# A change to a kernel

A Trainium2 kernel in raw Bass. Each change is traced through the code before it is run; then its result is given, and at the end why.

## The inputs

From the reference program:

~~~python
D_MODEL = 1024
BATCH = 1
SEQ = 256
DEPTH = 1
PLE_DIM = 256
RMS_EPS = 1e-6
A_HEAD_DIM = 64
A_HEADS = D_MODEL // 128
A_WIDTH = A_HEADS * A_HEAD_DIM
MOBA_BLOCK = 256
MOBA_TOPK = 3
Q_CHUNK = 16
REL_BUCKETS = 32
REL_MAX_EXACT = REL_BUCKETS // 2
REL_MAX_DIST = 128
B_HEAD_DIM = 64
B_HEADS = D_MODEL // 128
B_WIDTH = B_HEADS * B_HEAD_DIM
DECAY_RANK = 64
ICLR_RANK = 64
GN_EPS = 64e-5
A_COLS = 4 * A_WIDTH
RW_COLS = 4 * B_WIDTH + DECAY_RANK + ICLR_RANK
IN_COLS = A_COLS + RW_COLS + 2 * D_MODEL
DEPTH_2 = 2
MLA_HEADS = 4
QK_NOPE = 128
QK_ROPE = 64
V_HEAD = 128
Q_RANK = 384
KV_RANK = 256
ROPE_THETA = 10000.0
Q_BLOCK = 128
HG_HEADS = 4
HG_KEY = 128
HG_VAL = 128
HG_CHUNK = 64
MLA_WIDTH = MLA_HEADS * V_HEAD
HG_WIDTH = HG_HEADS * HG_VAL
HG_FDIM = HG_HEADS * HG_KEY
MIX_WIDTH = MLA_WIDTH + HG_WIDTH
IN_COLS_2 = Q_RANK + KV_RANK + QK_ROPE + 2 * HG_FDIM + 2 * HG_WIDTH
DENSE_FF = 2816
N_EXPERTS = 8
TOP_K = 2
EXPERT_FF = 3584
N_DENSE = (DEPTH_2 + 1) // 2
def setup_inputs(seed=0):
    out = dict(first_inputs(seed))
    for name, value in second_inputs(seed + 1).items():
        if name != "x":
            out[name + "_2"] = value
    return out
def setup_inputs(seed=0):
    import zlib
    import numpy as np
    out = dict(_drawn_inputs(seed))
    spreads = {}
    factors = {'ln_x_b': 2.746,
     'mix_norm_2': 3.002,
     'q_a_norm_2': 8.0,
     'kv_a_norm_2': 5.475,
     'hg_out_norm_2': 4.654,
     'ffn_norm_2': 8.0,
     'hg_lower_bounds_2': 3.458}
    for name, (base, spread) in spreads.items():
        noise = np.random.default_rng([zlib.crc32(name.encode()), seed]).standard_normal(out[name].shape)
        drawn = base * np.exp(spread * noise) if base else spread * noise
        out[name] = __import__('jax').numpy.asarray(drawn.astype(out[name].dtype))
    for name, factor in factors.items():
        out[name] = (out[name] * factor).astype(out[name].dtype)
    return out
~~~

## The kernel

This version passes the check below. Parts that the changes do not touch are left out, as marked.

~~~python
import math
from contextlib import ExitStack
import numpy as np
import concourse.bass as bass
from concourse import mybir
F32 = mybir.dt.float32
I32 = mybir.dt.int32
U32 = mybir.dt.uint32
ALU = mybir.AluOpType
ACT = mybir.ActivationFunctionType
AX = mybir.AxisListType
P = 128
SEQ = 256
NT = SEQ // P
DM = 1024
KD = DM // P
BANK = 512
BANKS = 8
# ... lines 19 to 22 left out
AH, AD = 8, 64
AW = AH * AD
BW = 512
RW = 4 * BW + 128
# ... lines 27 to 45 left out
def constant_squares():
# ... lines 47 to 49 left out
    sq = {
# ... lines 51 to 58 left out
        "carry": (row == P - 1) & (col == 0),
# ... lines 60 to 72 left out
    sq["shift"] = (col == row + 1).astype(np.float32) - (col == row)
# ... lines 74 to 104 left out
    def take(self, *shape):
        n = int(np.prod(shape))
        assert self.at + n <= self.size, (self.at, n, self.size)
        view = self.whole[:, self.at:self.at + n]
        self.at += n
        if len(shape) == 2:
            return view.rearrange("p (a b) -> p a b", b=shape[1])
        if len(shape) == 3:
            return view.rearrange("p (a b c) -> p a b c", b=shape[1], c=shape[2])
        return view
# ... lines 115 to 130 left out
class Core:
    def __init__(self, nc, ctx):
# ... lines 133 to 137 left out
        self.ps = [ctx.enter_context(nc.psum_tensor(f"bank{i}", [P, BANK], F32)) for i in range(BANKS)]
# ... lines 139 to 146 left out
        self.block = None
        self.met = 0
# ... lines 149 to 157 left out
    def add_weights(self, src, tiles, width, slots=SLOTS, slot=None):
        if slot is None:
            slot = min(range(slots), key=lambda i: self.last_in_slot[i])
        chunk = dict(slot=slot, src=src, tiles=tiles, width=width,
# ... lines 162 to 180 left out
class Phase:
    def __init__(self, core, *names):
        self.core, self.names = core, names
    def __enter__(self):
        core, self.sems = self.core, []
# ... lines 186 to 194 left out
        core = self.core
        core.met += 1
        @core.block.tensor
        def _(pe):
            pe.drain().then_inc(core.meeting, 1)
            pe.wait_ge(core.meeting, 4 * core.met)
        @core.block.vector
        def _(dve):
            dve.drain().then_inc(core.meeting, 1)
            dve.wait_ge(core.meeting, 4 * core.met)
        @core.block.scalar
        def _(act):
            act.drain().then_inc(core.meeting, 1)
            act.wait_ge(core.meeting, 4 * core.met)
        @core.block.gpsimd
        def _(pool):
            pool.drain().then_inc(core.meeting, 1)
            pool.wait_ge(core.meeting, 4 * core.met)
            for sem in self.sems:
                pool.sem_clear(sem)
# ... lines 215 to 219 left out
        self.core, self.names = core, names
# ... lines 221 to 227 left out
def wide(ap, n):
    return ap.unsqueeze(1).broadcast_to([ap.shape[0], n, ap.shape[1]])
# ... lines 230 to 233 left out
def gemm(core, lhsT, groups, evacuate, reader, beside=None, beside_vector=None):
    nc, ps = core.nc, core.ps
    items = [(g, c, tt) for g, (_, cols) in enumerate(groups) for c in range(len(cols)) for tt in range(NT)]
    end = max(ch for parts, _ in groups for ch, _, _ in parts) + 1
    with Phase(core, "product_ready", "emptied_by_vector", "emptied_by_scalar", "vector_steps",
# ... lines 239 to 241 left out
        def _(sp):
            core.load_weights(sp, end)
        @block.tensor
        def _(pe):
            first_item, release = 0, False
            for g, (parts, cols) in enumerate(groups):
                mine = [(first_item + n, it) for n, it in enumerate(items[first_item:first_item + NT * len(cols)])]
                for n_part, (ch, k0, tiles) in enumerate(parts):
                    core.wait_weights(pe, ch)
                    w = core.view(ch)
                    for j, (_, c, tt) in mine:
                        c0, width = cols[c]
                        if n_part == 0 and j >= BANKS:
                            who = reader(items[j - BANKS])
                            pe.wait_ge(emptied[who], sum(reader(it) == who for it in items[:j - BANKS + 1]))
                        for kt in range(tiles):
                            mm = pe.matmul(ps[j % BANKS][:, 0:width], lhsT[:, k0 + kt, tt * P:(tt + 1) * P],
                                           w[:, kt, c0:c0 + width], start=(n_part == 0 and kt == 0),
# ... lines 260 to 270 left out
        def _(dve):
            steps = Steps(dve, vector_steps)
            if beside_vector is not None:
                beside_vector(dve, steps)
            for j, it in enumerate(items):
                if reader(it) == "vector":
                    dve.wait_ge(product_ready, j + 1)
                    evacuate(nc.vector, steps, it, ps[j % BANKS]).then_inc(by_vector, 1)
        @block.scalar
        def _(act):
            steps = Steps(act, scalar_steps)
            if beside is not None:
                beside(act)
            for j, it in enumerate(items):
                if reader(it) == "scalar":
                    act.wait_ge(product_ready, j + 1)
                    evacuate(nc.scalar, steps, it, ps[j % BANKS]).then_inc(by_scalar, 1)
    core.consumed = end
def turn(core, pairs, rms=None, keep=None):
    nc, ps = core.nc, core.ps
# ... lines 291 to 297 left out
    blocks = [(i, tt, k0, min(4, src.shape[2] // P - k0)) for i, (src, _, _) in enumerate(pairs)
              for tt in range(NT) for k0 in range(0, src.shape[2] // P, 4)]
    with Phase(core, "squares_summed", "mean_ready", "root_ready", "scale_ready", "rows_scaled", "turned",
               "copied_by_vector", "copied_by_scalar") as (
            block, squares_summed, mean_ready, root_ready, scale_ready, rows_scaled, turned, by_vector, by_scalar):
        on_vector = [gain is not None or j % 2 == 0 for j, (i, _, _, _) in enumerate(blocks)
                     for gain in [pairs[i][2]]]
        @block.sync
        def _(sp):
            core.load_weights(sp, core.consumed)
        @block.tensor
        def _(pe):
            for j, (i, tt, k0, n) in enumerate(blocks):
                if rms:
                    pe.wait_ge(rows_scaled, i * NT + tt + 1)
                if j >= BANKS:
                    v = on_vector[j - BANKS]
                    pe.wait_ge(by_vector if v else by_scalar,
                               sum(1 for o in on_vector[:j - BANKS + 1] if o == v))
                for k in range(n):
                    mm = pe.transpose(ps[j % BANKS][:, k * P:(k + 1) * P],
                                      rows[i][:, tt, (k0 + k) * P:(k0 + k + 1) * P], ident)
                mm.then_inc(turned, 1)
        @block.vector
        def _(dve):
            if rms:
                for i, (src, _, _) in enumerate(pairs):
# ... lines 325 to 335 left out
                for i, (src, _, _) in enumerate(pairs):
# ... lines 337 to 340 left out
            for j, (i, tt, k0, n) in enumerate(blocks):
                if on_vector[j]:
# ... lines 343 to 345 left out
                    got = ps[j % BANKS][:, 0:n * P].rearrange("p (k t) -> p k t", t=P)
# ... lines 347 to 351 left out
        def _(act):
            if rms:
                act.wait_ge(mean_ready, 1)
                nc.scalar.activation(stat[:, 1, :], stat[:, 1, :], ACT.Sqrt).then_inc(root_ready, 1)
            for j, (i, tt, k0, n) in enumerate(blocks):
                if not on_vector[j]:
                    act.wait_ge(turned, j + 1)
                    nc.scalar.copy(pairs[i][1][:, k0:k0 + n, tt * P:(tt + 1) * P],
                                   ps[j % BANKS][:, 0:n * P].rearrange("p (k t) -> p k t", t=P)).then_inc(by_scalar, 1)
    core.main.back(mark)
def attention(core, heads, score_parts, scale, bias_of, v_of, finish, width, bias_in=None):
    nc, ps, ident = core.nc, core.ps, core.ident
# ... lines 364 to 370 left out
    with Phase(core, "scores_ready", "logits_ready", "max_ready", "probs_ready", "probs_turned", "probsT_ready",
# ... lines 372 to 375 left out
        def _(sp):
            core.load_weights(sp, core.consumed)
        @block.tensor
        def _(pe):
            def scores(h):
                if h >= 2:
                    pe.wait_ge(logits_ready, h - 1)
                for tt in range(NT):
                    parts = score_parts(h, tt)
                    for n, (a, b) in enumerate(parts):
# ... lines 386 to 389 left out
            for h in range(heads):
# ... lines 391 to 395 left out
                for n, (tt, kt) in enumerate(blocks):
# ... lines 397 to 430 left out
                   .then_inc(probsT_ready, 1)
                dve.wait_ge(recip_ready, h + 1)
                dve.wait_ge(mixed, h + 1)
                for tt in range(NT):
                    last = finish(dve, h, tt, ps[4 + h % 2][:, tt * width:(tt + 1) * width], recip[:, h, tt:tt + 1])
                last.then_inc(rows_out, 1)
        @block.scalar
        def _(act):
            for h in range(heads):
                act.wait_ge(max_ready, h + 1)
                for tt in range(NT):
                    nc.scalar.activation(logits[h % 2][:, tt, :], logits[h % 2][:, tt, :], ACT.Exp,
                                         bias=neg_max[:, h, tt:tt + 1], accum_out=total[:, h, tt:tt + 1])\
                       .then_inc(probs_ready, 1)
    core.main.back(mark)
def load_squares(core, sp, sem, *names, to=None):
    for n in names:
        i = SQUARES.index(n)
        sp.dma_start(to[n], core.squares[:, i * P:(i + 1) * P]).then_inc(sem, 16)
def rwkv(core, rw, yb, a):
    nc, ps = core.nc, core.ps
    main, scratch = core.main, core.scratch
    outer = (main.at, scratch.at)
    eC = main.take(2 * 4 * 2)
    bonus = main.take(2 * AH)
    names = ("excl", "incl", "same", "low0", "low1", "low2", "low3", "low4", "low5", "up0")
    masks = main.take(2 * P)
    sq = {n: main.take(P) for n in names[2:]}
    sq["excl"], sq["incl"] = masks[:, 0:P], masks[:, P:2 * P]
# ... lines 460 to 508 stand in the diff
    keep = scratch.at
    decay, rate, kk, kp, e_ex = (main.take(NT, BW) for _ in range(5))
    tmp = scratch.take(NT, BW)
    e_in, e_neg = scratch.take(NT, BW), scratch.take(NT, BW)
    params = main.take(5, BW)
    w0, a0, k_k, k_a, r_k = (params[:, i, :] for i in range(5))
    up = scratch.take(BW)
    codesT = main.take(SEQ)
    norm = main.take(3, 2 * BW // CH)
    with Phase(core, "parameters_in", "ups_in", "tanh_ready", "codes_turned", "codesT_ready", "low_rank_ready",
               "shifted_ready", "sigmoid_ready", "decays_summed", "exp_ready", "norm_squared", "norm_ready",
               "vector_steps") as (
            block, parameters_in, ups_in, tanh_ready, codes_turned, codesT_ready, low_rank_ready, shifted_ready,
            sigmoid_ready, decays_summed, exp_ready, norm_squared, norm_ready, vector_steps):
        @block.tensor
        def _(pe):
            pe.wait_ge(tanh_ready, NT)
            for tt in range(NT):
                mm = pe.transpose(ps[0][:, tt * P:(tt + 1) * P], rw[:, tt, 4 * BW:RW], core.ident)
            mm.then_inc(codes_turned, 1)
            pe.wait_ge(codesT_ready, 1)
            pe.wait_ge(ups_in, 32)
            for tt in range(NT):
                pe.matmul(ps[1 + tt][:, :], codesT[0:64, tt * P:(tt + 1) * P], up[0:64, :], start=True, stop=True)\
                  .then_inc(low_rank_ready, 1)
            for tt in range(NT):
                pe.matmul(ps[3 + tt][:, :], codesT[64:128, tt * P:(tt + 1) * P], up[64:128, :], start=True,
                          stop=True).then_inc(low_rank_ready, 1)
            pe.wait_ge(sigmoid_ready, 2)
            for tt in range(NT):
                pe.matmul(ps[5 + tt][:, :], sq["incl"], decay[:, tt, :], start=True, stop=True)
            for tt in range(NT):
                pe.matmul(ps[(7 + tt) % BANKS][:, :], sq["excl"], decay[:, tt, :], start=True, stop=True)
# ... lines 542 to 548 left out
        def _(act):
            act.dma_start(up[0:64, :], a["w_up"][0]).then_inc(ups_in, 16)
            act.dma_start(up[64:128, :], a["a_up"][0]).then_inc(ups_in, 16)
            for i, src in enumerate((a["w0"][0], a["a0"][0], a["k_k"][0], a["k_a"][0],
                                     a["r_k"][0].rearrange("h d -> (h d)"))):
                act.dma_start(params[:, i, :], spread(src, P)).then_inc(parameters_in, 16)
            for tt in range(NT):
                nc.scalar.activation(rw[:, tt, 4 * BW:4 * BW + 64], rw[:, tt, 4 * BW:4 * BW + 64], ACT.Tanh)\
# ... lines 557 to 564 left out
            for tt in range(NT):
                nc.scalar.activation(e_in[:, tt, :], ps[5 + tt][:, :], ACT.Exp, scale=DECAY)
                nc.scalar.activation(e_neg[:, tt, :], ps[5 + tt][:, :], ACT.Exp, scale=-DECAY)
                nc.scalar.activation(e_ex[:, tt, :], ps[(7 + tt) % BANKS][:, :], ACT.Exp, scale=DECAY)
            nc.scalar.activation(eC, ps[1][:, 0:16], ACT.Exp, scale=DECAY).then_inc(exp_ready, 1)
        @block.vector
        def _(dve):
# ... lines 572 to 575 left out
            for n, (dst, bias) in enumerate(((decay, w0), (rate, a0))):
# ... lines 577 to 579 left out
            step(dve.tensor_tensor(tmp, k, wide(k_k, NT), ALU.mult))
# ... lines 581 to 583 left out
            step(dve.tensor_tensor(rt, r, wide(r_k, NT), ALU.mult))
# ... lines 585 to 590 left out
            step(dve.scalar_tensor_tensor(out=kp, in0=rate, scalar=-1.0, in1=wide(k_a, NT), op0=ALU.add, op1=ALU.mult))
# ... lines 592 to 601 left out
    scratch.back(keep)
# ... lines 603 to 607 left out
    bkT = scratch.take(AH, 2 * P)
    xT = main.take(AH, P)
    x = scratch.take(AH, P)
    work = scratch.take(AH, P)
    for tt in range(NT):
        with Phase(core, "zeroed", "turned", "copied_by_vector", "copied_by_scalar", "scored", "masked",
# ... lines 614 to 620 left out
            def _(sp):
                core.load_weights(sp, core.consumed)
            @block.gpsimd
            def _(pool):
                pool.memset(bk[64:128, :, 0, :, :].rearrange("p n two t -> p n (two t)"), 0.0).then_inc(zeroed, 1)
                pool.memset(bk[0:64, :, 1, :, :].rearrange("p n two t -> p n (two t)"), 0.0).then_inc(zeroed, 1)
            @block.tensor
            def _(pe):
                for n, src in enumerate((at, rt, bt, kt)):
# ... lines 630 to 667 left out
            def _(act):
                act.wait_ge(turned, 2)
                nc.scalar.copy(ar[:, :, 1, :], ps[1][:, :].rearrange("p (n t) -> p n t", t=P)).then_inc(by_scalar, 1)
                act.wait_ge(turned, 4)
                for par in range(2):
                    rows = slice(64 * par, 64 * par + 64)
                    nc.scalar.copy(bk[rows, :, par, 1, :], ps[3][rows, :].rearrange("p (n t) -> p n t", t=P))\
                      .then_inc(by_scalar, 1)
            @block.vector
            def _(dve):
# ... lines 678 to 681 left out
                for par in range(2):
                    rows = slice(64 * par, 64 * par + 64)
# ... lines 684 to 692 left out
                for g in range(2):
                    heads = slice(4 * g, 4 * g + 4)
                    dve.wait_ge(lower_ready, g + 1)
                    step(dve.tensor_tensor(x[:, heads, :], ps[g][:, :].rearrange("p (n t) -> p n t", t=P),
                                           wide(sq["low0"], 4), ALU.mult))
                    step(dve.tensor_tensor(x[:, heads, :], x[:, heads, :], wide(core.ident, 4), ALU.add))
                    step(dve.tensor_tensor(xT[:, heads, :], scores[:, heads, 0:P], wide(sq["up0"], 4), ALU.mult))
                    dve.tensor_tensor(xT[:, heads, :], xT[:, heads, :], wide(core.ident, 4), ALU.add)\
                       .then_inc(inverse_ready, 1)
                for n in range(1, 6):
                    for g in range(2):
                        dve.wait_ge(first_product, 2 * (n - 1) + g + 1)
                        dve.tensor_tensor(work[:, 4 * g:4 * g + 4, :], ps[2 + g][:, :].rearrange("p (n t) -> p n t", t=P),
                                          wide(sq[f"low{n}"], 4), ALU.mult).then_inc(first_masked, 1)
                    for g in range(2):
                        heads = slice(4 * g, 4 * g + 4)
# ... lines 709 to 722 left out
        with Phase(core, "zeroed", "values_split", "state_ready", "right_side", "right_copied", "read_state",
# ... lines 724 to 728 left out
            def _(sp):
                core.load_weights(sp, core.consumed)
            @block.gpsimd
            def _(pool):
                for c in range(2):
                    other = slice(64 * (1 - c), 64 * (1 - c) + 64)
                    own = slice(64 * c, 64 * c + 64)
                    pool.memset(u_of[c][other, :], 0.0).then_inc(zeroed, 1)
                    pool.memset(v_of[c][other, :], 0.0).then_inc(values_split, 1)
                    pool.tensor_copy(v_of[c][own, :], v[own, tt, :]).then_inc(values_split, 1)
            @block.tensor
            def _(pe):
                for c in range(2):
# ... lines 742 to 763 left out
                    for pair in range(4):
                        cols = slice(pair * P, (pair + 1) * P)
                        pe.matmul(ps[3][:, cols], kt[:, tt, cols], v_of[c][:, cols], start=True, stop=False)
                        mm = pe.matmul(ps[3][:, cols], bt[:, tt, cols], u_of[c][:, cols], start=False, stop=True)
                    mm.then_inc(gained, 1)
                    pe.wait_ge(solution_whole, c + 1)
                for h in range(AH):
                    cols = slice(h * 64, (h + 1) * 64)
                    pe.matmul(ps[5][:, cols], scores[:, h, 3 * P:4 * P], v[:, tt, cols], start=True, stop=False)
                    mm = pe.matmul(ps[5][:, cols], scores[:, h, P:2 * P], u_all[:, cols], start=False, stop=True)
                mm.then_inc(parts_ready, 1)
            @block.scalar
            def _(act):
                for c in range(2):
                    own = slice(64 * c, 64 * c + 64)
                    act.wait_ge(right_side, c + 1)
                    nc.scalar.copy(rhs, ps[c][:, :]).then_inc(right_copied, 1)
                    act.wait_ge(read_state, c + 1)
                    nc.scalar.copy(carried[own, :], ps[4 + 2 * c][own, :]).then_inc(parts_copied, 1)
                    act.wait_ge(solved, c + 1)
                    act.wait_ge(solution_split, c + 1)
                    nc.scalar.copy(u_all[own, :], ps[2][own, :]).then_inc(solution_whole, 1)
            @block.vector
            def _(dve):
# ... lines 788 to 792 left out
                for c in range(2):
                    own = slice(64 * c, 64 * c + 64)
# ... lines 795 to 797 left out
                    step(dve.tensor_tensor(fall, wide(sq["same"], 4), tall(eC[:, i:i + 7:2], P), ALU.mult))
# ... lines 799 to 806 left out
    scratch.back(keep)
    ln = main.take(2, BW)
    stat = main.take(4, 2 * AH)
    sqr = scratch.take(NT, BW)
    gate = scratch.take(NT, BW)
    extra = scratch.take(NT, BW)
    by_head = lambda t: t.rearrange("p t (h d) -> p (t h) d", d=64)
    with Phase(core, "norms_in", "var_ready", "root_ready", "gate_ready", "bonus_ready", "vector_steps") as (
            block, norms_in, var_ready, root_ready, gate_ready, bonus_ready, vector_steps):
        @block.sync
        def _(sp):
            core.load_weights(sp, core.consumed)
        @block.scalar
        def _(act):
            act.dma_start(ln[:, 0, :], spread(a["ln_x_w"][0], P)).then_inc(norms_in, 16)
            act.dma_start(ln[:, 1, :], spread(a["ln_x_b"][0], P)).then_inc(norms_in, 16)
            act.wait_ge(var_ready, 1)
            nc.scalar.activation(stat[:, 2, :], stat[:, 1, :], ACT.Sqrt).then_inc(root_ready, 1)
            nc.scalar.activation(gate, z, ACT.Silu).then_inc(gate_ready, 1)
        @block.gpsimd
        def _(pool):
            pool.tensor_tensor(extra.rearrange("p t (h d) -> p t h d", d=64),
                               v.rearrange("p t (h d) -> p t h d", d=64),
                               bonus.rearrange("p (t h) -> p t h", t=NT).unsqueeze(3).broadcast_to([P, NT, AH, 64]),
                               ALU.mult).then_inc(bonus_ready, 1)
        @block.vector
        def _(dve):
# ... lines 834 to 836 left out
            step(dve.tensor_tensor(by_head(y), by_head(y), tall(stat[:, 0, :], 64), ALU.subtract))
# ... lines 838 to 844 left out
            step(dve.tensor_tensor(y, y, wide(ln[:, 0, :], NT), ALU.mult))
            step(dve.tensor_tensor(y, y, wide(ln[:, 1, :], NT), ALU.add))
# ... lines 847 to 851 left out
    scratch.back(outer[1])
def begin(core, a, rows, gains, sources):
    nc, ps, h, uT = core.nc, core.ps, core.h, core.uT
# ... lines 855 to 858 left out
    scaled = core.main.take(NT, DM)
    stat = core.main.take(3, NT)
    core.lines = line = nc.dram_tensor("bias_lines", (AH, P * BANK + BANK), F32, kind="Internal").ap()
    blocks = [(tt, k0) for tt in range(NT) for k0 in (0, 4)]
    gain = gains["g_pre"]
    with Phase(core, "table_in", "marking_in", "last_row", "table_wide", "rows_ready", "rows_copied", "vector_steps",
# ... lines 865 to 868 left out
        def _(sp):
            for tt in range(NT):
                sp.dma_start(h[:, tt, :], a["x"][0, tt * P:(tt + 1) * P, :]).then_inc(core.rows_in, 16)
            load_squares(core, sp, core.ident_in, "ident", to=dict(ident=core.ident))
# ... lines 873 to 882 left out
            load_squares(core, sp, core.later_in, "before", "ones", to=dict(before=core.before, ones=core.ones))
            core.later = 16 * (1 + len(gains) - 1 + 2)
        @block.gpsimd
        def _(pool):
            pool.memset(table, 1.0).then_inc(last_row, 1)
        @block.tensor
        def _(pe):
# ... lines 890 to 898 left out
            for j, (tt, k0) in enumerate(blocks):
                pe.wait_ge(rows_scaled, tt + 1)
                for k in range(k0, k0 + 4):
                    mm = pe.transpose(ps[j][:, (k - k0) * P:(k - k0 + 1) * P], scaled[:, tt, k * P:(k + 1) * P], core.ident)
# ... lines 903 to 905 left out
        def _(dve):
# ... lines 907 to 910 left out
            for tt in range(NT):
                last = dve.tensor_tensor_reduce(scaled[:, tt, :], h[:, tt, :], h[:, tt, :], 1.0 / DM, 0.0, ALU.mult,
# ... lines 913 to 917 left out
            for tt in range(NT):
                dve.tensor_scalar(scaled[:, tt, :], h[:, tt, :], stat[:, 2, tt:tt + 1], None, ALU.mult)\
                   .then_inc(rows_scaled, 1)
            dve.wait_ge(core.ident_in, 32)
            for j, (tt, k0) in enumerate(blocks):
# ... lines 923 to 926 left out
        def _(act):
# ... lines 928 to 936 left out
            for g in range(2):
                heads = slice(4 * g, 4 * g + 4)
# ... lines 939 to 942 left out
def angles(core, dve, step):
# ... lines 944 to 946 left out
    step(dve.tensor_tensor(angle, tall(core.pos, ROPE // 2), wide(core.inv, NT), ALU.mult))
# ... lines 948 to 957 left out
def read_bias(core, act, bias):
    for n, out in enumerate((core.cos, core.sin)):
# ... lines 960 to 963 left out
    for tt in range(NT):
# ... lines 965 to 967 left out
def rotate(core, q, proj, turned_rows):
# ... lines 969 to 974 left out
    with Phase(core, "vector_steps", "pool_steps") as (block, vector_steps, pool_steps):
        @block.sync
        def _(sp):
            core.load_weights(sp, core.consumed)
        @block.vector
        def _(dve):
            step = Steps(dve, vector_steps)
            dve.tensor_copy(heads(both, 5)[:, :, 0:HM, :], heads(q, HM)[:, :, :, NOPE:NOPE + ROPE])
            step(dve.tensor_copy(both[:, :, 4 * ROPE:5 * ROPE], proj[:, :, 640:704]))
            x1, x2 = heads(both, 5)[:, :, :, 0:32], heads(both, 5)[:, :, :, 32:64]
            out = heads(turned_rows, 6)
            dve.tensor_tensor(heads(t[0], 5), x1, spin(cos), ALU.mult)
            dve.tensor_tensor(heads(t[1], 5), x2, spin(sin), ALU.mult)
            dve.tensor_tensor(heads(t[2], 5), x1, spin(sin), ALU.mult)
            step(dve.tensor_tensor(heads(t[3], 5), x2, spin(cos), ALU.mult))
            dve.tensor_tensor(out[:, :, 0:5, 0:32], heads(t[0], 5), heads(t[1], 5), ALU.subtract)
            step(dve.tensor_tensor(out[:, :, 0:5, 32:64], heads(t[2], 5), heads(t[3], 5), ALU.add))
            step(dve.tensor_copy(out[:, :, 5, :], out[:, :, 4, :]))
    core.main.back(mark)
def hgrn(core, proj, mix, layer, a):
    nc, ps = core.nc, core.ps
# ... lines 996 to 1001 left out
    with Phase(core, "spread_ready", "bound_ready", "sigmoids", "clamped", "logs", "vector_steps") as (
            block, spread_ready, bound_ready, sigmoids, clamped, logs, vector_steps):
        @block.sync
        def _(sp):
            core.load_weights(sp, core.consumed)
        @block.scalar
        def _(act):
            nc.scalar.activation(q, hq, ACT.Sigmoid).then_inc(sigmoids, 1)
            nc.scalar.activation(lf, hf, ACT.Sigmoid).then_inc(sigmoids, 1)
            nc.scalar.activation(k, hf, ACT.Sigmoid, scale=-1.0).then_inc(sigmoids, 1)
            nc.scalar.activation(gate, hg, ACT.Sigmoid).then_inc(sigmoids, 1)
            if layer:
                act.wait_ge(spread_ready, 1)
                nc.scalar.activation(low[:, 0, :], low[:, 0, :], ACT.Sigmoid).then_inc(bound_ready, 1)
            act.wait_ge(clamped, 2)
            nc.scalar.activation(lf, lf, ACT.Ln).then_inc(logs, 1)
            nc.scalar.activation(hf, hf, ACT.Ln).then_inc(logs, 1)
        @block.vector
        def _(dve):
            step = Steps(dve, vector_steps)
            if layer:
                dve.tensor_tensor(low[:, 0, :], low[:, 1, :], low[:, 0, :], ALU.subtract).then_inc(spread_ready, 1)
# ... lines 1024 to 1026 left out
                step(dve.tensor_tensor(lf, lf, wide(low[:, 1, :], NT), ALU.mult))
                step(dve.tensor_tensor(lf, lf, wide(low[:, 0, :], NT), ALU.add))
                step(dve.tensor_tensor(k, k, wide(low[:, 1, :], NT), ALU.mult))
# ... lines 1030 to 1049 left out
    with Phase(core, "sums_ready", "falls_ready", "sides_ready", "scores_ready", "picked", "values_ready",
# ... lines 1051 to 1054 left out
        def _(sp):
            core.load_weights(sp, core.consumed)
        @block.tensor
        def _(pe):
# ... lines 1059 to 1073 left out
            for n in range(n_levels):
# ... lines 1075 to 1080 left out
                for tt in range(NT if n < LEVELS else 1):
                    for h in range(HH):
                        cols = slice(h * P, (h + 1) * P)
                        right = side[:, tt, cols] if n < LEVELS else side[:, 1, cols]
                        mm = pe.matmul(ps[4 + 2 * ((n + 1) % 2) + tt][:, cols], side[:, tt, cols], right,
# ... lines 1086 to 1088 left out
            for tt in range(NT):
                for h in range(HH):
                    cols = slice(h * P, (h + 1) * P)
                    if tt:
                        pe.matmul(ps[tt][:, cols], cross[:, cols], hi[:, 0, cols], start=True, stop=False)
                    mm = pe.matmul(ps[tt][:, cols], att[:, tt, cols], hi[:, tt, cols], start=(tt == 0), stop=True)
            mm.then_inc(values_ready, 1)
        @block.scalar
        def _(act):
            for n in range(n_levels):
                act.wait_ge(sums_ready, n + 1)
                if n >= 2:
                    act.wait_ge(sides_ready, n - 1)
                for tt in range(NT):
                    nc.scalar.activation(e[n % 2][:, tt, :], ps[2 * (n % 2) + tt][:, :], ACT.Exp).then_inc(falls_ready, 1)
            act.wait_ge(mean_ready, 1)
            nc.scalar.activation(rms[:, 1, :], rms[:, 0, :], ACT.Sqrt).then_inc(root_ready, 1)
        @block.vector
        def _(dve):
            step = Steps(dve, vector_steps)
            def pick(n):
                dve.wait_ge(scores_ready, n + 1)
                for tt in range(NT):
                    got = ps[4 + 2 * (n % 2) + tt][:, :].rearrange("p (h t) -> p h t", h=HH)
                    into = att[:, tt, :].rearrange("p (h t) -> p h t", h=HH)
                    if n == 0:
                        last = dve.tensor_tensor(into, got, wide(core.ident, HH), ALU.mult)
                    elif n <= LEVELS:
                        last = dve.copy_predicated(into, wide(sq[f"pick{n - 1}"], HH).bitcast(I32), got)
# ... lines 1118 to 1153 left out
            step(dve.tensor_tensor(per(o), per(o), wide(gain, NT * HH), ALU.mult))
# ... lines 1155 to 1157 left out
def rms_rows(core, src, gain, into, add, out=None, gain_in=None):
# ... lines 1159 to 1162 left out
    kind = Alone if out is not None else Phase
# ... lines 1164 to 1166 left out
        def _(sp):
            core.load_weights(sp, core.consumed)
            if out is not None:
                for tt in range(NT):
                    sp.wait_ge(rows_ready, tt + 1)
                    sp.dma_start(out[tt * P:(tt + 1) * P, :], into[:, tt, :]).then_inc(rows_out, 16)
                sp.wait_ge(rows_out, 16 * NT)
        @block.scalar
        def _(act):
            act.wait_ge(mean_ready, 1)
            nc.scalar.activation(stat[:, 1, :], stat[:, 1, :], ACT.Sqrt).then_inc(root_ready, 1)
# ... lines 1178 to 1199 left out
def route(core, r):
    nc, ps = core.nc, core.ps
    mark = core.main.at
    router, before, ones = core.router, core.before, core.ones
# ... lines 1204 to 1211 left out
    with Phase(core, "numbers_ready", "logits_ready", "lead_ready", "share_ready",
# ... lines 1213 to 1215 left out
        def _(sp):
            core.load_weights(sp, core.consumed)
        @block.gpsimd
        def _(pool):
            pool.iota(names_i, [[1, NAMES]], base=0, channel_multiplier=0).then_inc(numbers_ready, 1)
        @block.tensor
        def _(pe):
            for tt in range(NT):
                for k in range(KD):
                    mm = pe.matmul(ps[0][:, tt * NE:(tt + 1) * NE], core.uT[:, k, tt * P:(tt + 1) * P], router[:, k, :],
                                   start=(k == 0), stop=(k == KD - 1))
            mm.then_inc(logits_ready, 1)
            pe.wait_ge(chosen_ready, 1)
            pe.matmul(ps[1][:, 0:NE], before, r.chosen[:, 0, :], start=True, stop=True)
            pe.matmul(ps[1][:, NE:2 * NE], before, r.chosen[:, 1, :], start=True, stop=False)
            pe.matmul(ps[1][:, NE:2 * NE], ones, r.chosen[:, 0, :], start=False, stop=True)
            pe.matmul(ps[1][:, 2 * NE:3 * NE], ones, r.chosen[:, 0, :], start=True, stop=False)
            pe.matmul(ps[1][:, 2 * NE:3 * NE], ones, r.chosen[:, 1, :], start=False, stop=True).then_inc(ranks_ready, 1)
        @block.scalar
        def _(act):
            act.wait_ge(lead_ready, 1)
            nc.scalar.activation(share[:, 0, :], lead, ACT.Sigmoid).then_inc(share_ready, 1)
            nc.scalar.activation(share[:, 1, :], lead, ACT.Sigmoid, scale=-1.0).then_inc(share_ready, 1)
        @block.vector
        def _(dve):
# ... lines 1241 to 1249 left out
            dve.tensor_tensor(lead, top[:, :, 0], top[:, :, 1], ALU.subtract).then_inc(lead_ready, 1)
            for tt in range(NT):
                for n, out in enumerate((first, second)):
# ... lines 1253 to 1269 left out
        take = core.main.take
# ... lines 1271 to 1286 left out
def experts_first(core, a, r, xn, gain):
    nc, ps, h, ident = core.nc, core.ps, core.h, core.ident
    mark = core.main.at
    take = core.main.take
# ... lines 1291 to 1300 left out
    lower, upper = slice(0, 64), slice(64, 128)
    quarter = [slice(32 * q, 32 * q + 32) for q in range(4)]
    with Phase(core, "places_ready", "gathered", "xg_ready", "gate64", "up64", "gate32", "up32", "silu64", "silu32",
               "hid64", "hid32", "turned", "hidT_ready", "down64", "down32", "ys_by_vector", "ys_by_scalar",
               "scattered", "added", "vector_steps") as (
            block, places_ready, gathered, xg_ready, gate64, up64, gate32, up32, silu64, silu32,
            hid64, hid32, turned, hidT_ready, down64, down32, ys_by_vector, ys_by_scalar,
            scattered, added, vector_steps):
        @block.sync
        def _(sp):
            core.load_weights(sp, core.consumed)
            for n in range(SLOTS, NE * LOADS):
                e, i = n // LOADS, n % LOADS
                sp.wait_ge(core.weights_used, used0 + n - SLOTS + 1)
                sp.dma_start(expert_slot(core, i), expert_weight(a, e, i)).then_inc(core.landed[i % SLOTS], 16)
        @block.tensor
        def _(pe):
            def landed(e, i):
                pe.wait_ge(core.landed[i % SLOTS], landed0[i % SLOTS] + 16 * (3 * e + i // SLOTS))
            def gather(e, release):
# ... lines 1321 to 1325 left out
                for j, bank in enumerate((wide_out[x], narrow_out[x])):
                    for k in range(4):
                        rows = slice((4 * j + k) * P, (4 * j + k + 1) * P)
# ... lines 1329 to 1335 left out
            def chunk(e, c, release):
# ... lines 1337 to 1346 left out
                for k in range(KD):
                    for n, half in enumerate((lower, upper)):
# ... lines 1349 to 1361 left out
            def turn_chunk(e, c, release):
# ... lines 1363 to 1367 left out
                elif e:
                    pe.wait_ge(added, 4 * e)
# ... lines 1370 to 1374 left out
            def scatter(e, tt, release, banks):
# ... lines 1376 to 1378 left out
                elif banks is turn_out:
                    pe.wait_ge(added, 4 * e + 2)
# ... lines 1381 to 1386 left out
            def down(e, c):
# ... lines 1388 to 1390 left out
                for k in range(4):
                    first, last = c + k == 0, c == NC - 1 and k == 3
                    for n, half in enumerate((lower, upper)):
# ... lines 1394 to 1454 left out
        def _(dve):
# ... lines 1456 to 1464 left out
            def take_gathered(e):
                x = (NC * e) % 2
                for j, bank in enumerate((wide_out[x], narrow_out[x])):
# ... lines 1468 to 1472 left out
            def add(e, tt, banks):
                dve.wait_ge(scattered, 2 * e + tt + 1)
                for half in range(2):
                    cols = slice(half * BANK, (half + 1) * BANK)
                    dve.tensor_tensor(h[:, tt, cols], h[:, tt, cols], banks[half][:, :], ALU.add).then_inc(added, 1)
# ... lines 1478 to 1512 left out
    core.moe_landed = [n + 48 * NE for n in core.moe_landed]
def experts_rest(core, a, r, xn, gain):
    nc, ps, h = core.nc, core.ps, core.h
    mark = core.main.at
    take = core.main.take
# ... lines 1518 to 1528 left out
    with Alone(core, "places_ready", "spread_turned", "spread_copied", "gathered", "gathered_copied", "gate_ready",
               "up_ready", "silu_ready", "hid_ready", "turned", "hidT_ready", "down_ready", "ys_by_vector",
               "ys_by_scalar", "spread_ready", "scattered", "added", "slots_granted") as (
            block, places_ready, spread_turned, spread_copied, gathered, gathered_copied, gate_ready, up_ready,
            silu_ready, hid_ready, turned, hidT_ready, down_ready, ys_by_vector, ys_by_scalar, spread_ready,
            scattered, added, slots_granted):
# ... lines 1535 to 1553 left out
        def _(pe):
            def one_round(n):
                if n:
                    pe.wait_ge(added, 4 + 4 * NE * n)
# ... lines 1558 to 1586 left out
                with pe.Fori(0, NE) as e:
                    pe.wait_ge(gathered_copied, e * 2 + (2 * (NE + 1) * n + 2))
                    for i in range(2 * NC):
                        c = i // 2
                        if i % 2 == 0:
                            pe.wait_ge(hid_ready, e * NC + (NE * NC * n + (2 if c == 0 else c + 1)))
                            if c < 2:
                                pe.wait_ge(added, e * 4 + (4 * NE * n + 2 + 2 * c))
# ... lines 1595 to 1647 left out
        def _(dve):
            def one_round(n):
                slots = r.numbers[:, FIRST + n * P:FIRST + (n + 1) * P]
                for e in range(NE + 1):
                    for tt in range(NT):
                        cols = slice(e * P, (e + 1) * P)
                        if e == NE:
                            dve.memset(place[:, tt, cols], 0.0)
                            continue
                        dve.tensor_scalar(place[:, tt, cols], slots, r.rank[:, tt, e:e + 1],
                                          r.chosen[:, tt, e:e + 1], ALU.is_equal, ALU.mult)
                        last = dve.tensor_scalar(gated[:, tt, cols], slots, r.rank[:, tt, e:e + 1],
# ... lines 1660 to 1671 left out
                if n == 0:
                    dve.nop().then_inc(hid_ready, 2)
                    dve.nop().then_inc(added, 4)
                take_gathered(0)
                with dve.Fori(0, NE) as e:
# ... lines 1677 to 1685 left out
                    for tt in range(NT):
                        for half in range(2):
                            dve.wait_ge(scattered, e * 4 + (4 * NE * n + 2 * tt + half + 1))
                            cols = slice(half * BANK, (half + 1) * BANK)
                            dve.tensor_tensor(h[:, tt, cols], h[:, tt, cols], ps[2 * tt + half][:, :], ALU.add)                               .then_inc(added, 1)
# ... lines 1691 to 1694 left out
def program(nc, a, out, constants):
    ctx = ExitStack()
    with ctx:
        core = Core(nc, ctx)
        core.squares, core.buckets, causal_dram, core.inv_freq, core.chunk_pairs = constants
        main = core.main
        core.scratch = Region(core.ring[:, 5:7, :].rearrange("p a n -> p (a n)"), 2 * SLOT)
        core.h = h = main.take(NT, DM)
        core.uT = uT = main.take(KD, SEQ)
        core.ident = main.take(P)
        gains = dict(g_pre=main.take(KD))
        sources = dict(g_pre=a["g_pre"][0])
# ... lines 1707 to 1710 left out
        core.cos, core.sin = main.take(NT, ROPE // 2), main.take(NT, ROPE // 2)
        def columns(w, c0, width, slots=SLOTS):
            return core.add_weights(w[:, c0:c0 + width].rearrange("(k p) n -> p k n", p=P), w.shape[0] // P, width, slots)
# ... lines 1714 to 1716 left out
        in_cols = [(c, BANK) for c in range(0, 4 * AW, BANK)] + \
                  [(4 * AW + c, min(BANK, RW - c)) for c in range(0, RW, BANK)] + \
                  [(4 * AW + RW + c, BANK) for c in range(0, 2 * DM, BANK)]
# ... lines 1720 to 1727 left out
        for layer in range(2):
            p = dict(in2=[columns(a["w_in_2"][layer], c, w) for c, w in in2_cols],
# ... lines 1730 to 1737 left out
        core.moe_used = len(core.plan)
# ... lines 1739 to 1742 left out
        core.moe_landed = [core.plan[core.moe_used + i]["landed"] for i in range(SLOTS)]
        core.slots_now = 5
        core.lines_written = ctx.enter_context(nc.semaphore("lines_written"))
        core.bias_in = ctx.enter_context(nc.semaphore("bias_in"))
        core.later_in = ctx.enter_context(nc.semaphore("later_in"))
        core.router, core.before, core.ones = main.take(KD, NE), main.take(P), main.take(P)
        bias = core.scratch.take(AH, BANK)
        bias_rows = core.scratch.take(AH, BANK)
        core.rows_in = ctx.enter_context(nc.semaphore("rows_in"))
        core.ident_in = ctx.enter_context(nc.semaphore("ident_in"))
        core.positions_in = ctx.enter_context(nc.semaphore("positions_in"))
        core.reduced = ctx.enter_context(nc.semaphore("angles_reduced"))
        stages = ctx.enter_context(ExitStack())
        core.block = stages.enter_context(nc.Block())
        whole_main = main.size
        core.pos_i = main.take_top(NT).bitcast(I32)
        core.pos, core.inv = main.take_top(NT), main.take_top(ROPE // 2)
        core.angle, core.turns, core.turned_by = (main.take_top(NT, ROPE // 2) for _ in range(3))
# ... lines 1761 to 1763 left out
        rw = main.take(NT, RW)
        block_one = main.at
        acol = main.take(NT, 4 * AW)
        def store_in(eng, steps, item, psum):
# ... lines 1768 to 1773 left out
            elif c < 4 * AW + RW:
# ... lines 1775 to 1782 left out
        gemm(core, uT, [([(ch, 0, KD)], [(0, w)]) for ch, (_, w) in zip(c_in, in_cols)], store_in, reads_in,
             beside=lambda act: read_bias(core, act, bias), beside_vector=lambda dve, steps: angles(core, dve, steps))
# ... lines 1785 to 1791 left out
        def finish_a(dve, hd, tt, product, recip):
            cols = slice(hd * AD, (hd + 1) * AD)
# ... lines 1794 to 1801 left out
        core.slots_now = SLOTS
# ... lines 1803 to 1805 left out
        core.hgrn_squares = {n: hgrn_sq[:, i, :] for i, n in enumerate(hgrn_names)}
        core.out_norms = main.take_top(2, P)
        core.bounds = main.take_top(2, 512)
# ... lines 1809 to 1813 left out
            def _(sp):
                core.free(sp)
                sp.dma_start(g_post, spread(a["g_post"][0], P)).then_inc(core.later_in, 16)
                sp.dma_start(p_rows, a["p"][0, 0].rearrange("(t p) d -> p t d", p=P)).then_inc(core.later_in, 16)
                sp.dma_start(causal, causal_dram).then_inc(core.later_in, 16)
                load_squares(core, sp, core.later_in, *hgrn_names, to=core.hgrn_squares)
                for i in range(2):
                    sp.dma_start(core.out_norms[:, i, :], spread(a["hg_out_norm_2"][i], P)).then_inc(core.later_in, 16)
                    sp.dma_start(core.bounds[:, i, :], spread(a["hg_lower_bounds_2"][i], P)).then_inc(core.later_in, 16)
                core.load_weights(sp, core.consumed)
# ... lines 1824 to 1847 left out
        gemm(core, uT, [([(ch, 0, KD)], [(0, BANK)]) for ch in c_out], store(y), alternate)
        with Phase(core) as (block,):
            @block.sync
            def _(sp):
                core.load_weights(sp, core.consumed)
            @block.tensor
            def _(pe):
                pe.wait_ge(core.later_in, core.later)
            @block.vector
            def _(dve):
                dve.wait_ge(core.later_in, core.later)
            @block.scalar
            def _(act):
                act.wait_ge(core.later_in, core.later)
# ... lines 1862 to 1870 left out
        gemm(core, uT, [([(ch, 0, KD)], [(0, BANK)]) for ch in c_ple],
             lambda eng, steps, item, psum: eng.activation(sig[:, item[2], item[0] * BANK:(item[0] + 1) * BANK],
                                                           psum[:, :], ACT.Sigmoid), lambda item: "scalar")
        with Phase(core, "vector_steps") as (block, vector_steps):
            @block.sync
            def _(sp):
                core.load_weights(sp, core.consumed)
            @block.vector
            def _(dve):
                step = Steps(dve, vector_steps)
                step(dve.tensor_tensor(sig, sig, embed, ALU.mult))
                step(dve.tensor_tensor(h, h, sig, ALU.add))
        main.back(block_one - NT * RW - NT * 2 * DM - 2 * NT * AW)
        def add_to_h(eng, steps, item, psum):
            g, c, tt = item
            cols = slice((g + c) * BANK, (g + c + 1) * BANK)
            return eng.tensor_tensor(h[:, tt, cols], h[:, tt, cols], psum[:, :], ALU.add)
        for layer, plan in enumerate(layers):
# ... lines 1889 to 1899 left out
            def store_parts(dst, widths):
                def evacuate(eng, steps, item, psum):
                    _, c, tt = item
                    c0, w = widths[c]
# ... lines 1904 to 1916 left out
                def _(dve):
                    for n, (src, d) in enumerate(((q, NOPE + ROPE), (kv, NOPE + VD))):
                        dve.tensor_copy(nopes[:, :, n * 512:(n + 1) * 512].rearrange("p t (h d) -> p t h d", h=HM),
                                        src.rearrange("p t (h d) -> p t h d", d=d)[:, :, :, 0:NOPE])
# ... lines 1921 to 1925 left out
                def _(dve):
                    dve.memset(kpe, 0.0).then_inc(zeroed, 1)
                    dve.wait_ge(zeroed, 1)
                    for par in range(2):
                        half = slice(64 * par, 64 * par + 64)
                        dve.tensor_copy(kpe[half, par, :], spunT[half, 2, :])
# ... lines 1932 to 1966 left out
                    def _(sp):
                        core.free(sp)
                        sp.dma_start(final_gain, spread(a["final_norm_2"], P)).then_inc(final_in, 16)
# ... lines 1970 to 2008 left out
~~~

## The check

Each version is built for the chip and then run in the instruction-level simulator with its race detector on. The run must end, and the outputs must be finite and agree with the reference within bounds. A version can fail by a data race, a semaphore race, a deadlock, NaN or inf, wrong values, a read of memory that it has not written, or a refusal by the build. The simulator fills memory that was never written with NaN and refuses most reads of bytes that still belong to an earlier tile.

## Change 1, to the kernel above

~~~diff
--- before.py
+++ after.py
@@ -460,49 +460,44 @@
     pairs_of = main.take(2)
     inner = (main.at, scratch.at)
     mu = scratch.take(RW)
-    moved = [scratch.take(BANK) for _ in range(4)]
-    shift, carry = scratch.take(P), scratch.take(P)
+    prev = scratch.take(NT, RW)
     widths = [(c, min(BANK, RW - c)) for c in range(0, RW, BANK)]
-    with Phase(core, "constants_in", "matrices_in", "differences", "scaled", "added") as (
-            block, constants_in, matrices_in, differences, scaled, added):
+    with Phase(core, "constants_in", "matrices_in", "first_row", "differences", "scaled",
+               *(f"previous_in{n}" for n in range(len(widths)))) as (
+            block, constants_in, matrices_in, first_row, differences, scaled, *previous_in):
         @block.sync
         def _(sp):
             core.load_weights(sp, core.consumed)
         @block.scalar
         def _(act):
-            load_squares(core, act, matrices_in, "shift", "carry", to=dict(shift=shift, carry=carry))
+            for n, (c0, w) in enumerate(reversed(widths)):
+                cols = slice(c0, c0 + w)
+                act.dma_start(prev[1:P, :, cols], rw[0:P - 1, :, cols]).then_inc(previous_in[n], 16)
+                act.dma_start(prev[0:1, 1, cols], rw[P - 1:P, 0, cols]).then_inc(previous_in[n], 16)
             act.dma_start(mu, spread(a["mu_shift"][0], P)).then_inc(constants_in, 16)
             load_squares(core, act, matrices_in, *names, to=sq)
             act.dma_start(pairs_of, core.chunk_pairs).then_inc(matrices_in, 16)
+        @block.vector
+        def _(dve):
+            dve.wait_ge(first_row, 1)
+            for n, (c0, w) in enumerate(reversed(widths)):
+                cols = slice(c0, c0 + w)
+                dve.wait_ge(previous_in[n], 32)
+                dve.tensor_tensor(prev[:, :, cols], prev[:, :, cols], rw[:, :, cols], ALU.subtract).then_inc(differences, 1)
+                if n == 0:
+                    dve.wait_ge(constants_in, 16)
+                dve.wait_ge(differences, n + 1)
+                dve.tensor_tensor(prev[:, :, cols], prev[:, :, cols], wide(mu[:, cols], NT), ALU.mult).then_inc(scaled, 1)
+        @block.gpsimd
+        def _(pool):
+            pool.memset(prev[0:1, 0, :], 0.0).then_inc(first_row, 1)
+            for n, (c0, w) in enumerate(reversed(widths)):
+                cols = slice(c0, c0 + w)
+                pool.wait_ge(scaled, n + 1)
+                pool.tensor_tensor(rw[:, :, cols], rw[:, :, cols], prev[:, :, cols], ALU.add)
         @block.tensor
         def _(pe):
-            pe.wait_ge(matrices_in, 16 * (3 + len(names)))
-            for n, (c0, w) in enumerate(widths):
-                if n >= 4:
-                    pe.wait_ge(scaled, 2 * (n - 3))
-                pe.matmul(ps[2 * n % BANKS][:, 0:w], shift, rw[:, 0, c0:c0 + w], start=True, stop=True)
-                pe.matmul(ps[(2 * n + 1) % BANKS][:, 0:w], shift, rw[:, 1, c0:c0 + w], start=True, stop=False)
-                pe.matmul(ps[(2 * n + 1) % BANKS][:, 0:w], carry, rw[:, 0, c0:c0 + w], start=False,
-                          stop=True).then_inc(differences, 1)
-        @block.vector
-        def _(dve):
-            dve.wait_ge(constants_in, 16)
-            for n, (c0, w) in enumerate(widths):
-                dve.wait_ge(differences, n + 1)
-                for tt in range(NT):
-                    j = 2 * n + tt
-                    if j >= 4:
-                        dve.wait_ge(added, j - 3)
-                    dve.tensor_tensor(moved[j % 4][:, 0:w], ps[j % BANKS][:, 0:w], mu[:, c0:c0 + w], ALU.mult)\
-                       .then_inc(scaled, 1)
-        @block.gpsimd
-        def _(pool):
-            for n, (c0, w) in enumerate(widths):
-                for tt in range(NT):
-                    j = 2 * n + tt
-                    pool.wait_ge(scaled, j + 1)
-                    pool.tensor_tensor(rw[:, tt, c0:c0 + w], rw[:, tt, c0:c0 + w], moved[j % 4][:, 0:w], ALU.add)\
-                        .then_inc(added, 1)
+            pe.wait_ge(matrices_in, 16 * (1 + len(names)))
     scratch.back(inner[1])
     r, k, v, z = (rw[:, :, i * BW:(i + 1) * BW] for i in range(4))
     rt, kt, bt, at = (scratch.take(NT, BW) for _ in range(4))
~~~

### Trace

1. The diff in order.
 - Allocation: `moved`, `shift` and `carry` go; `prev = scratch.take(NT, RW)` arrives.
 - Semaphores: `added` goes; `first_row` and `previous_in0..4` arrive; `matrices_in`, `constants_in`, `differences` and `scaled` stay.
 - Scalar queue: the load of `shift` and `carry` becomes ten SBUF to SBUF copies from `rw` to `prev`.
 - Vector: subtract and multiply in `prev`, whole chunk, both tiles.
 - GpSimd: a memset of row 0 of tile 0, then one add per chunk into `rw`.
 - Tensor: three matmuls per chunk go; the wait becomes `16 * (1 + len(names))`.

2. Space. RW = 4*512+128 = 2176. Old scratch use here: 2176 + 4*512 + 256 = 4480 floats. New: 2176 + 2*2176 = 6528 floats. Does it fit? After `scratch.back(inner[1])` the same region takes `rt, kt, bt, at` (4096), then `tmp` (1024), `e_in, e_neg` (2048) and `up` (512), which is 7680 floats from the same mark. The passing code already fits 7680, so 6528 fits with 4608 bytes per partition less than that peak. Main's mark does not move.

3. Widths are (0,512), (512,512), (1024,512), (1536,512), (2048,128), walked reversed: n=0 is columns 2048:2176, n=2 is 1024:1536, n=4 is 0:512. Five chunks, five `previous_in`. Scalar, Vector and GpSimd all use `enumerate(reversed(widths))`, so n names the same columns on each. `reversed` is called anew in each body on a list, so no iterator runs dry. The starred target takes the last five names, after `scaled`, in the order in which they are passed.

4. Coverage of `prev` for chunk n. `prev[1:P, :, cols]` gets rows 1..127 of both tiles; `prev[0:1, 1, cols]` gets row 0 of tile 1; `pool.memset(prev[0:1, 0, :], 0.0)` gets row 0 of tile 0 over all 2176 columns. Together they cover 128 rows by 2 tiles, without overlap. Is any byte read before it is written? Vector does `wait_ge(first_row, 1)` and `wait_ge(previous_in[n], 32)` before the subtract. No byte is left unwritten.

5. Can the 32 be met early? Two copies add 16 each to `previous_in[n]`. The first has 127 partitions as its slowest dimension, so by the Trainium skill's DMA page few engines carry it and the sequencer posts the rest of the 16 at once. A threshold of 16 would be unsafe. The wait is for 32, the total of every increment that this semaphore ever gets, so it passes only when both copies have landed. Each chunk has its own semaphore, so no later copy can fill in for an earlier one. Descriptors for the first copy are about 127*2 runs, far below 65,535.

6. Are the copies legal? Source and destination are both SBUF and float32, with no cast. The partition is dim 0 in both patterns, counts 127/2/w on both sides, later steps 2176 and 1 within the row. `rw[P-1:P, 0, cols]` to `prev[0:1, 1, cols]` is one partition of w elements on each side. A shift by one partition is allowed for a DMA, where addresses are free on each side. The compute operands all start at partition 0.

7. Does a copy read `rw` after it is overwritten? GpSimd writes `rw[:, :, cols]` for n only after `scaled` reaches n+1. Vector increments `scaled` once per chunk: n=0 gives 1, n=2 gives 3, n=4 gives 5. Its multiply for n follows `differences` >= n+1, whose subtract followed `previous_in[n]` >= 32. Hence both copies of chunk n, which read `rw` in those columns only, have finished, and the subtract's read of `rw` has too. The copies of n+1 still in flight read other columns. Does the strided pattern with both tiles make a false overlap? Chunk 0 touches 2048:2176 and 4224:4352 of the flat row; chunk 1 touches 1536:2048 and 3712:4224. Their bytes are disjoint. Interleaved columns on two engines also occur in `ar[:, :, 1, :]`, though Vector's lines for the other half are left out.

8. First read of `rw` by DMA. Its writers are the evacuations in `gemm`. The Phase exit has each compute engine drain and increment `meeting`, and Scalar waits for `4 * core.met`. Scalar issues the new copies after that wait, and the DMA cannot start before issue. Thus the read is ordered.

9. What did the bytes under `prev` hold? The scratch region earlier held `bias` and `bias_rows`. The lines of their last use are partly left out; the engines' own accesses end at the earlier meetings, and the previous version already wrote the first 4480 floats here, beginning with DMA into `mu`. `load_weights` keeps to `core.slots_now = 5` while ring slots 5 and 6 are scratch; the printed reset to `SLOTS` stands after `finish_a`, and the call to `rwkv` itself is left out. The later 7680 float use of the same bytes shows the region belongs to this function.

10. Vector inside a chunk. Subtract writes `prev` with in0 the same access pattern, then `dve.wait_ge(differences, n + 1)`, then multiply in place. The Vector page warns that a same-engine read after write needs a semaphore; this wait supplies it. `mu` is covered by `constants_in` >= 16, its sole DMA, waited at n=0 and true for later n. `wide(mu[:, cols], NT)` is [128, 2, w], matching `prev[:, :, cols]`.

11. GpSimd. The memset is followed by an add that reads `prev` row 0; `scaled` >= 1 implies that Vector saw `first_row`, so the memset is complete. All operands are SBUF. Successive adds touch disjoint columns and their operands all start at partition 0, so the Q7 cores need no order between them.

12. Tensor's wait: `names` has 10 entries, so `load_squares` adds 160 and `pairs_of` 16, total 176; the wait is 16*(1+10) = 176. The old total of 208 lost exactly two squares. An over-wait would have hung, but the count agrees. Nothing waits on `added` any more, and the removed matmul waits on `scaled` leave with their matmuls.

13. Cycle? Scalar waits on nothing; GpSimd's memset comes before its first wait; Vector waits on both, GpSimd on Vector. There is no loop. At exit, `first_row`, `constants_in`, all `previous_in`, `differences` (5), `scaled` (5) and `matrices_in` have each been waited to their full value before the meeting, so `pool.sem_clear` is ordered.

14. Values. Old `shift` is (col == row+1) minus (col == row), giving x[t-1] - x[t], with `carry` adding rw[127, tile 0] to row 0 of tile 1. New: row p gets p-1, row 0 of tile 1 gets row 127 of tile 0, row 0 of tile 0 gets 0, minus `rw`, times `mu`, plus `rw`. The result is the same. The reuse of `prev` by `bt`, `at`, `tmp`, `e_in` and `e_neg` starts after the meeting.

15. Weighing: no fault follows from the printed lines. The riskiest new access is the DMA read of `rw` beside GpSimd's in-place update of it, closed by `dve.wait_ge(previous_in[n], 32)` ahead of `scaled` and `pool.wait_ge(scaled, n + 1)`. The small remaining doubt is in the unprinted lines around the scratch region. The forecast is a pass.

Verdict before the run: it passes the check (chance of passing: 91 in 100).

### Result

The version passed the check.

## Why change 1 passed

A near version failed with a semaphore race:

~~~text
SemaphoreRace: DVE (I-931) waits for semaphore $148 previous_in_1 >= 32, which can be met by Activation (I-905) (incremented it to 16), Activation (I-906) (incremented it to 32) and also by Activation (I-908) (incremented it to 64), Activation (I-909) (incremented it to 80): on hardware the wait may pass after either.
~~~

From that version to this one:

~~~diff
--- before.py
+++ after.py
@@ -463,6 +463,7 @@
     prev = scratch.take(NT, RW)
     widths = [(c, min(BANK, RW - c)) for c in range(0, RW, BANK)]
-    with Phase(core, "constants_in", "matrices_in", "first_row", "previous_in", "differences", "scaled") as (
-            block, constants_in, matrices_in, first_row, previous_in, differences, scaled):
+    with Phase(core, "constants_in", "matrices_in", "first_row", "differences", "scaled",
+               *(f"previous_in{n}" for n in range(len(widths)))) as (
+            block, constants_in, matrices_in, first_row, differences, scaled, *previous_in):
         @block.sync
         def _(sp):
@@ -470,8 +471,8 @@
         @block.scalar
         def _(act):
-            for c0, w in reversed(widths):
+            for n, (c0, w) in enumerate(reversed(widths)):
                 cols = slice(c0, c0 + w)
-                act.dma_start(prev[1:P, :, cols], rw[0:P - 1, :, cols]).then_inc(previous_in, 16)
-                act.dma_start(prev[0:1, 1, cols], rw[P - 1:P, 0, cols]).then_inc(previous_in, 16)
+                act.dma_start(prev[1:P, :, cols], rw[0:P - 1, :, cols]).then_inc(previous_in[n], 16)
+                act.dma_start(prev[0:1, 1, cols], rw[P - 1:P, 0, cols]).then_inc(previous_in[n], 16)
             act.dma_start(mu, spread(a["mu_shift"][0], P)).then_inc(constants_in, 16)
             load_squares(core, act, matrices_in, *names, to=sq)
@@ -482,5 +483,5 @@
             for n, (c0, w) in enumerate(reversed(widths)):
                 cols = slice(c0, c0 + w)
-                dve.wait_ge(previous_in, 32 * n + 32)
+                dve.wait_ge(previous_in[n], 32)
                 dve.tensor_tensor(prev[:, :, cols], prev[:, :, cols], rw[:, :, cols], ALU.subtract).then_inc(differences, 1)
                 if n == 0:
~~~

The easiest place to break is Vector's wait before it subtracts from `prev`. Scalar issues ten copies with no wait between them, so copies of later chunks can finish while earlier ones are still moving. Here the copies of chunk n increment `previous_in[n]`, and `dve.wait_ge(previous_in[n], 32)` asks for 16 + 16, everything that semaphore receives. No other copy can supply part of it.

The near version used one `previous_in` for all ten copies and waited for `32 * n + 32`. Its message says that the wait for 32 can be met by I-905 and I-906, and also by I-908 and I-909. The first two are likely the copies of columns 2048:2176, the other two likely copies of later chunks. The message states the checker's rule: different increments can meet the wait.

The DMA page gives the same rule for the chip: only the full count means landed, and transfers in flight together that are waited for separately need separate semaphores. Vector could otherwise subtract rows of `prev` not yet landed.

The same wait also protects `rw`: the subtract follows both copies, `scaled` follows the multiply, and GpSimd's in-place add waits for `scaled` at n + 1.

The trace in hindsight. The forecast was right. Step 5 decided it: each chunk has its own semaphore and the wait is for all 32, which is exactly what the near version lacked. Step 7 carries that wait on to the update of `rw`. Recounted: 6528 floats against the later 7680, ten copies over five chunks, `matrices_in` at 176. Step 9 rested partly on left-out lines and on inference about who owns the scratch bytes; step 8 also took the writers of `rw` from lines only partly printed. The pass settles both doubts for the simulator, not for the chip.

To carry over. When a change replaces on-chip work by several DMAs issued without waits between them, check that each group waited for separately has its own semaphore and that the wait equals that group's full total.
